# A change to a kernel

A Trainium2 kernel in raw Bass. Each change is traced through the code before it is run; then its result is given, and at the end why.

## The inputs

From the reference program:

~~~python
D_MODEL = 1024
BATCH = 1
SEQ = 1024
DEPTH = 1
DEC_BATCH = 8
DEC_SEQ = 16
PAST_LEN = 512
CHUNK = 64
N_META = 16
HEAD_DIM = 64
FOX_HEADS = 8
SWA_HEADS = 8
SWA_KV_HEADS = 2
WINDOW = 128
WINDOW_CHUNKS = WINDOW // CHUNK
SWA_BUF = min(WINDOW, PAST_LEN)
D_FF = 4 * D_MODEL
ROPE_THETA = 10000.0
Q_BLOCK = 128
EPS = 1e-6
FORGET_BIAS_INIT = 3.0
FOX_W = FOX_HEADS * HEAD_DIM
SWA_QW = SWA_HEADS * HEAD_DIM
SWA_KVW = SWA_KV_HEADS * HEAD_DIM
IN_SIZES = (FOX_W, FOX_W, FOX_W, FOX_HEADS, SWA_QW, SWA_KVW, SWA_KVW, D_MODEL, D_MODEL)
D_IN = sum(IN_SIZES)
kernel_name = "fox_swa_sink_meta_streaming_encoder_step"
_drawn_inputs = setup_inputs
def setup_inputs(seed: int = 0) -> dict:
    key = jax.random.key(seed)
    ks = jax.random.split(key, 20)
    nrm = lambda k, shape, scale: jax.random.normal(k, shape, jnp.float32) * scale
    return {
        'x_prompt': nrm(ks[0], (BATCH, SEQ, D_MODEL), 1.0),
        'x_sample': nrm(ks[1], (DEC_BATCH, DEC_SEQ, D_MODEL), 1.0),
        'cache_fox_k': nrm(ks[2], (DEPTH, DEC_BATCH, PAST_LEN, FOX_HEADS, HEAD_DIM), 1.0),
        'cache_fox_v': nrm(ks[3], (DEPTH, DEC_BATCH, PAST_LEN, FOX_HEADS, HEAD_DIM), 1.0),
        'cache_fox_logf': jax.nn.log_sigmoid(FORGET_BIAS_INIT + nrm(ks[4], (DEPTH, DEC_BATCH, PAST_LEN, FOX_HEADS), 1.0)),
        'cache_swa_k': nrm(ks[5], (DEPTH, DEC_BATCH, SWA_BUF, SWA_KV_HEADS, HEAD_DIM), 1.0),
        'cache_swa_v': nrm(ks[6], (DEPTH, DEC_BATCH, SWA_BUF, SWA_KV_HEADS, HEAD_DIM), 1.0),
        'meta_tokens': nrm(ks[7], (N_META, D_MODEL), 1.0),
        'w_in': nrm(ks[8], (DEPTH, D_MODEL, D_IN), D_MODEL ** -0.5),
        'b_forget': FORGET_BIAS_INIT + nrm(ks[9], (DEPTH, FOX_HEADS), 0.1),
        'attn_sinks': nrm(ks[10], (DEPTH, SWA_HEADS), 0.5),
        'w_o_fox': nrm(ks[11], (DEPTH, FOX_W, D_MODEL), FOX_W ** -0.5),
        'w_o_swa': nrm(ks[12], (DEPTH, SWA_QW, D_MODEL), SWA_QW ** -0.5),
        'w_out': nrm(ks[13], (DEPTH, D_MODEL, D_MODEL), D_MODEL ** -0.5),
        'g_pre_mix': 1.0 + nrm(ks[14], (DEPTH, D_MODEL), 0.05),
        'g_post_mix': 1.0 + nrm(ks[15], (DEPTH, D_MODEL), 0.05),
        'g_pre_mlp': 1.0 + nrm(ks[16], (DEPTH, D_MODEL), 0.05),
        'g_post_mlp': 1.0 + nrm(ks[17], (DEPTH, D_MODEL), 0.05),
        'w_up': nrm(ks[18], (DEPTH, D_MODEL, D_FF), D_MODEL ** -0.5),
        'w_down': nrm(ks[19], (DEPTH, D_FF, D_MODEL), D_FF ** -0.5),
    }
def setup_inputs(seed=0):
    import zlib
    import numpy as np
    out = dict(_drawn_inputs(seed))
    spreads = {}
    factors = {'attn_sinks': 8.0}
    for name, (base, spread) in spreads.items():
        noise = np.random.default_rng([zlib.crc32(name.encode()), seed]).standard_normal(out[name].shape)
        drawn = base * np.exp(spread * noise) if base else spread * noise
        out[name] = __import__('jax').numpy.asarray(drawn.astype(out[name].dtype))
    for name, factor in factors.items():
        out[name] = (out[name] * factor).astype(out[name].dtype)
    return out
~~~

## The kernel

This version passes the check below. Parts that the changes do not touch are left out, as marked.

~~~python
from contextlib import ExitStack
import concourse.bass as bass
from concourse import mybir
P = 128
F32 = mybir.dt.float32
F32R = mybir.dt.float32r
ALU = mybir.AluOpType
ACT = mybir.ActivationFunctionType
AX_X = mybir.AxisListType.X
D = 1024
KT = D // P
META, SEQ, STREAMS, NEW = 16, 1024, 8, 16
PAST, SBUF_WIN = 512, 128
SAMPLE = STREAMS * NEW
TOK = SEQ + SAMPLE
NT = META + TOK
KEYS = META + SEQ
S0 = KEYS
# ... lines 19 to 43 left out
SIDE = 16
# ... lines 45 to 52 left out
FOX_C = [6 + sum(len(fox_chunks(m % 8)) for m in range(n)) for n in range(SIDE + 1)]
FOX_R = [6 + sum(len(fox_rounds(m % 8)) for m in range(n)) for n in range(SIDE + 1)]
FC, FR = FOX_C[SIDE], FOX_R[SIDE]
# ... lines 56 to 61 left out
def layer(nc, I, O, scratch):
    o_scr, sig_scr, h_scr = scratch
    keep = ExitStack()
    with keep:
        def sb(name, shape, dt=F32, ctx=keep):
            return ctx.enter_context(nc.sbuf_tensor(name, shape, dt))
        def sem(name):
            return keep.enter_context(nc.semaphore(name))
# ... lines 70 to 84 left out
        small = sb("small", [P, 160])
        mx, nm, ssum, rinv = small[:, 0:12], small[:, 12:16], small[:, 16:24], small[:, 24:28]
        esink, sinkcur, bf = small[:, 28:32], small[:, 32:34], small[0:8, 34:35]
        sinkb, sinkrow = small[:, 36:44], small[:, 44:45]
        ssq, var, rv, rstd = small[:, 48:60], small[:, 60:72], small[:, 72:84], small[:, 84:96]
        nt1, nt2, ssq2 = small[:, 96:108], small[:, 108:120], small[:, 120:140]
        A = ExitStack()
        cst = sb("cst", [P, C_ALL], ctx=A)
        Xh = sb("Xh", [P, KT * NT], F32R, A)
        Xl = sb("Xl", [P, KT * NT], F32R, A)
        A1 = ExitStack()
        xt = [sb(f"xt{t}", [P, D], ctx=A1) for t in range(10)]
        gpre = sb("gpre", [P, D], ctx=A1)
        junk = sb("junk", [P, D], ctx=A1)
        A1.close()
        A2k = ExitStack()
        qTs = sb("qTs", [P, 4 * P], ctx=A2k)
        kTs = sb("kTs", [P, 4 * P], ctx=A2k)
        vTs = sb("vTs", [P, 4 * P], ctx=A2k)
        qbs = sb("qbs", [P, 4 * P], ctx=A2k)
        kbT = sb("kbT", [P, NT], ctx=A2k)
        vball = sb("vball", [P, 12 * P], ctx=A2k)
        vbs = sb("vbs", [P, P], ctx=A2k)
        lfq = sb("lfq", [8, NT], ctx=A2k)
# ... lines 109 to 122 stand in the diff
        selcur = sb("selcur", [8, 2 * P], ctx=A2)
# ... lines 124 to 144 stand in the diff
        A2k.close()
        A.close()
        Mk = ExitStack()
        Mh = sb("Mh", [P, KT * TOK], F32R, Mk)
        Ml = sb("Ml", [P, KT * TOK], F32R, Mk)
# ... lines 150 to 158 stand in the diff
        wol = sb("wol", [P, 8 * D], F32R, B2)
        gpost = sb("gpost", [P, D], ctx=B2)
        gmlp = sb("gmlp", [P, D], ctx=B2)
        xr = [sb(f"xr{s}", [P, D], ctx=B2) for s in range(2)]
        tb = [sb(f"tb{s}", [P, D], ctx=B2) for s in range(2)]
        jk = sb("jk", [P, D], ctx=B2)
        B2.close()
        B3 = ExitStack()
        Uh = sb("Uh", [P, GRP * TOK], F32R, B3)
        Ul = sb("Ul", [P, GRP * TOK], F32R, B3)
        yacc = sb("yacc", [P, TT * D], ctx=B3)
        dh = sb("dh", [P, GRP * D], F32R, B3)
        dl = sb("dl", [P, GRP * D], F32R, B3)
        B3.close()
        Mk.close()
        E1 = ExitStack()
        hend = sb("hend", [P, TT * D], ctx=E1)
        gend = sb("gend", [P, D], ctx=E1)
        jend = sb("jend", [P, D], ctx=E1)
        E1.close()
        Xh3 = Xh[:, :].rearrange("p (k n) -> p k n", k=KT)
        Xl3 = Xl[:, :].rearrange("p (k n) -> p k n", k=KT)
        Mh3 = Mh[:, :].rearrange("p (k n) -> p k n", k=KT)
        Ml3 = Ml[:, :].rearrange("p (k n) -> p k n", k=KT)
        Oh3 = Oh[:, :].rearrange("p (k n) -> p k n", k=KT)
        Ol3 = Ol[:, :].rearrange("p (k n) -> p k n", k=KT)
        raw_full = [sem(f"raw_full{s}") for s in range(2)]
        w_hi, w_lo = sem("w_hi"), sem("w_lo")
        gemm_done = sem("gemm_done")
        bank_free = [sem(f"bank_free{c}") for c in range(3)]
        tp_full = sem("tp_full")
        tp_free = [sem(f"tp_free{s}") for s in range(2)]
        sc_full, sc_free = sem("sc_full"), sem("sc_free")
        cst_in, cst_r = sem("cst_in"), sem("cst_r")
        x_in = [sem(f"x_in{t}") for t in range(10)]
        g_in, ssq_done, rstd_done, x_chain = sem("g_in"), sem("ssq_done"), sem("rstd_done"), sem("x_chain")
        sq_done, xs_done, x_hi, x_lo = sem("sq_done"), sem("xs_done"), sem("x_hi"), sem("x_lo")
        lf_chain, lf_act, lf_done, lf_out = sem("lf_chain"), sem("lf_act"), sem("lf_done"), sem("lf_out")
        zero_u, zero_s, y_zero, one_set = sem("zero_u"), sem("zero_s"), sem("y_zero"), sem("one_set")
        cur_copied, kv_out, tab_in = sem("cur_copied"), sem("kv_out"), sem("tab_in")
        nm_done, p_done, sum_inv, m_done = sem("nm_done"), sem("p_done"), sem("sum_inv"), sem("m_done")
        pv_done, o_done, o_out = sem("pv_done"), sem("o_done"), sem("o_out")
        es_done, tot_done = sem("es_done"), sem("tot_done")
        gate_1, sig_done, sig_out = sem("gate_1"), sem("sig_done"), sem("sig_out")
        rope_sh, rope_a, rope_b = sem("rope_sh"), sem("rope_a"), sem("rope_b")
        vb_done, kb_out = sem("vb_done"), sem("kb_out")
        swa_cur, q_moved, qk_moved = sem("swa_cur"), sem("q_moved"), sem("qk_moved")
# ... lines 206 to 212 stand in the diff
        g2_in, g3_in, rv_done = sem("g2_in"), sem("g3_in"), sem("rv_done")
        xr_in = [sem(f"xr_in{e}") for e in range(2)]
        dn_full, dn_free = sem("dn_full"), sem("dn_free")
        hT_full, hT_free, h_hi = sem("hT_full"), [sem(f"hT_free{e}") for e in range(2)], sem("h_hi")
        h_done, hn_done, sq_a, sq_b = sem("h_done"), sem("hn_done"), sem("sq_a"), sem("sq_b")
        h_out = [sem(f"h_out{e}") for e in range(2)]
        u_hi, u_sq, u_lo, d_hi, d_lo = sem("u_hi"), sem("u_sq"), sem("u_lo"), sem("d_hi"), sem("d_lo")
        yn_done, y_done, y_out = sem("yn_done"), [sem(f"y_done{e}") for e in range(2)], sem("y_out")
        def cols_of(w, c0, reg=None, step=0):
            v = w.rearrange("(k p) n -> p k n", p=P)
            cs_ = bass.ds(reg * step + c0, P) if step else slice(c0, c0 + P)
            return [(lambda d: d[:, 0:4, :], v[:, 0:4, cs_]), (lambda d: d[:, 4:8, :], v[:, 4:8, cs_])]
        def cols_qb(reg):
            v = I["w_in"].rearrange("(k p) n -> p k n", p=P)
            return [(lambda d, g=g: d[:, :, g * DH:(g + 1) * DH],
                     v[:, :, bass.ds(reg * DH + (COL_QB + g * 4 * DH), DH)]) for g in range(2)]
        def cols_gate(g0, reg=None, step=0):
            return cols_of(I["w_in"], COL_GA + g0 * P, reg, step * P)
        def load(sp, U, parts):
            if not isinstance(U.n, int) or U.n >= 2:
                sp.wait_ge(w_lo, U.n - 1)
            dst = raw[U.slot][:, :].rearrange("p (k n) -> p k n", k=KT)
            for part, src in parts:
# ... lines 236 to 261 left out
        def apart(eng):
            eng.wait_ge(cst_in, 32)
        def at(eng, x):
            return x if isinstance(x, int) else eng.snap(eng.to_reg(x))
        def gemm_wait(eng, U, c):
            eng.wait_ge(gemm_done, U.n * 3 + (c + 1))
# ... lines 268 to 273 left out
        def norm_sp(sp):
            sp.dma_start(ident[:, :], I["cst"][:, C_ID:C_ID + P]).then_inc(cst_in, 16)
            sp.dma_start(cst[:, :], I["cst"]).then_inc(cst_in, 16)
            for t in range(10):
                sp.dma_start(xt[t][0:XROWS[t], :], XSRC[t]).then_inc(x_in[t], 16)
# ... lines 279 to 288 left out
        def norm_act(act):
            act.wait_ge(x_chain, 1)
            for t in range(10):
                act.wait_ge(x_in[t], 16)
# ... lines 293 to 300 left out
            for t in range(10):
                n, c0 = XROWS[t], XCOL[t]
                for h in range(2):
                    act.wait_ge(tp_full, 2 * t + h + 1)
# ... lines 305 to 341 left out
        def norm_pe(pe):
            pe.wait_ge(cst_in, 32)
            for t in range(10):
# ... lines 345 to 351 left out
                for h in range(2):
# ... lines 353 to 357 left out
                    last.then_inc(tp_full, 1)
# ... lines 359 to 362 left out
        class Count:
            def __init__(self, b, per=0, it=0):
                self.slot = b % 2
                self.n = b + per * it if per else b
                self.half = b // 2 + (per // 2) * it if per else b // 2
        def later(base, d):
            return Count(base[0] + d, base[1], base[2])
        def positive(x):
            return not isinstance(x, int) or x > 0
        def round_fill(pe, R, blocks, n=P, m=P):
            if positive(R.half):
                pe.wait_ge(tp_free[R.slot], R.half)
            for j, src in enumerate(blocks):
                last = nc.tensor.transpose(four(tp[R.slot])[0:n, j, 0:m], src, ident[0:m, 0:m])
            last.then_inc(tp_full, 1)
        def round_read(eng, R):
            eng.wait_ge(tp_free[R.slot], R.half + 1)
        def rounds_read(eng, Rs):
            last = [(R.slot, at(eng, R.half + 1)) for R in list({R.slot: R for R in Rs}.values())]
            apart(eng)
            for slot, n in last:
                eng.wait_ge(tp_free[slot], n)
        def chunk_slot(pe, C):
            if positive(C.n) and not (isinstance(C.n, int) and C.n < 2):
                pe.wait_ge(sc_free, C.n - 1)
            return sc[C.slot]
        lz, le, lw_, ll, ld = (t[0:8, 0:NT] for t in (qcur, kcur, nB, nC, ktm))
# ... lines 390 to 393 left out
        def lf_dve(v):
# ... lines 395 to 410 left out
            nc.vector.memset(PT[0][0:8, 0:KEYS], 1.0).then_inc(lf_chain, 1)
            v.wait_ge(lf_chain, 8)
            nc.vector.tensor_tensor_scan(cum_lf[:, 0:KEYS], PT[0][0:8, 0:KEYS], lfq[:, 0:KEYS], 0.0,
# ... lines 414 to 419 left out
        def unit_read(eng, U):
            n = at(eng, U.n + 1)
            apart(eng)
            for c in range(3):
                eng.wait_ge(bank_free[c], n)
# ... lines 425 to 431 left out
        def kv_read(v, U, c, p, dst, first_round):
            if c == 0 and positive(p):
                v.wait_ge(cur_copied, p * 4)
                v.wait_ge(qk_moved, p * 2)
                v.wait_ge(tp_full, p * FR + (FOX_RB - FR + first_round + 3))
# ... lines 437 to 439 left out
        def gate_act(act, U, c, g):
            if c == 0 and positive(g):
                act.wait_ge(sig_out, g * 16)
# ... lines 443 to 451 left out
        def gate_store(sp, g):
            sp.wait_ge(sig_done, g * 3 + 3)
            dst = sig_scr[g * P:g * P + P, :] if isinstance(g, int) else sig_scr[bass.ds(g * P, P), :]
            sp.dma_start(dst, sig[:, :]).then_inc(sig_out, 16)
# ... lines 456 to 476 left out
        FOX_RB = NORM_R
        SWA_RB = FOX_RB + 4 * FR + 4
        SWA_CB = 4 * FC
        SAM_RB, SAM_CB = SWA_RB + 4 * SIDE, SWA_CB + 4 * SIDE
        class Fox:
            fox = True
            def __init__(self, p, it=None):
                self.p = p if it is None else it
                self.it = it
                self.N = self.p * SIDE
            def chunk(self, d):
                return Count(d, FC, self.it) if self.it is not None else Count(FC * self.p + d)
            def round(self, d):
                return Count(FOX_RB + d, FR, self.it) if self.it is not None else Count(FOX_RB + FR * self.p + d)
# ... lines 491 to 494 left out
            def blocks(self, n):
                h, i = divmod(n, 8)
                return [(k, P * j, vcur[0:k, P * j + DH * h:P * j + DH * h + DH])
                        for j, k in enumerate([P] * (i + 1) + [META])]
        class Swa:
            fox = False
            def __init__(self, r, it=None):
                self.p = r if it is None else it
                self.it = it
                self.N = self.p * SIDE + 4 * SIDE
            def chunk(self, d):
                return Count(SWA_CB + d, SIDE, self.it) if self.it is not None else Count(SWA_CB + SIDE * self.p + d)
            def round(self, d):
                return Count(SWA_RB + d, SIDE, self.it) if self.it is not None else Count(SWA_RB + SIDE * self.p + d)
# ... lines 509 to 519 left out
        def item_scores(pe, A_, n):
# ... lines 521 to 523 left out
            for C, a, b in A_.chunks(n):
                bank = chunk_slot(pe, C)
                if A_.fox:
                    diag = b == META + P * (i + 1)
                    last = nc.tensor.matmul(bank[:, 0:b - a], q_, kcur[hp, a:b], start=True, stop=not diag)
# ... lines 529 to 538 left out
        def item_max(v, A_, n):
            h, i = divmod(n, 8)
            ms, us, parts = 3 * (n % 4), u[n % 2], A_.chunks(n)
            full = [at(v, C.n + 1) for C, _, _ in parts]
# ... lines 543 to 546 left out
            v.wait_ge(tp_full, turned)
            if n == 0 and A_.fox:
                v.wait_ge(sc_free, ready)
            if n == 0 and not A_.fox:
                v.wait_ge(swa_cur, ready)
            for j, (C, a, b) in enumerate(parts):
# ... lines 553 to 555 left out
                bias = ckb[h][:, a:b] if A_.fox else cst[:, C_BAND0:C_BAND0 + b] if i == 0 else cst[:, C_BAND:C_BAND + b]
                init = -3e38 if A_.fox else sinkcur[:, h:h + 1]
                nc.vector.tensor_tensor_reduce(us[:, a:b], sc[C.slot][:, 0:b - a], bias, 1.0, init, ALU.subtract,
                                               ALU.max, mx[:, ms + j:ms + j + 1]).then_inc(sc_free, 1)
            v.wait_ge(sc_free, parts[-1][0].n + 1)
# ... lines 561 to 570 left out
        def item_inv(v, A_, n):
            s_ = slice(n % 4, n % 4 + 1)
            v.wait_ge(p_done, A_.N + (n + 1))
            if not A_.fox:
                t_ = slice(4 + n % 4, 5 + n % 4)
                v.wait_ge(es_done, A_.p * SIDE + (n + 1))
                nc.vector.tensor_tensor(ssum[:, t_], ssum[:, s_], esink[:, s_], ALU.add).then_inc(tot_done, 1)
                v.wait_ge(tot_done, A_.p * SIDE + (n + 1))
                s_ = t_
            nc.vector.reciprocal(rinv[:, n % 4:n % 4 + 1], ssum[:, s_]).then_inc(sum_inv, 1)
        def item_turn(pe, A_, n):
            pe.wait_ge(p_done, A_.N + (n + 1))
            bl = A_.blocks(n)
            for R, a, b in A_.rounds(n):
                round_fill(pe, R, [u[n % 2][:, c0:c0 + P] for _, c0, _ in bl[a:b]])
        def item_turned(act, A_, n):
            if positive(A_.N) or n >= 2:
                act.wait_ge(pv_done, A_.N + (n - 1))
            for R, a, b in A_.rounds(n):
                act.wait_ge(tp_full, R.n + 1)
                nc.scalar.activation(PT[n % 2][:, P * a:P * b], tp[R.slot][:, 0:P * (b - a)],
                                     ACT.Copy).then_inc(tp_free[R.slot], 1)
        def item_values(pe, A_, n):
            rounds_read(pe, [R for R, _, _ in A_.rounds(n)])
# ... lines 595 to 597 left out
            for j, (k, _, val) in enumerate(bl):
                last = nc.tensor.matmul(po[:, 0:DH], PT[n % 2][0:k, P * j:P * j + P], val,
                                        start=(j == 0), stop=(j == len(bl) - 1))
            last.then_inc(pv_done, 1)
        def item_out(v, A_, n):
            h, i = divmod(n, 8)
            v.wait_ge(pv_done, A_.N + (n + 1))
# ... lines 605 to 612 left out
        STEPS = SIDE + 3
# ... lines 614 to 616 left out
        def steps_pe(pe, A_, jobs):
            for s in range(STEPS):
                if 0 <= s - 2 < SIDE:
                    item_turn(pe, A_, s - 2)
                if s < SIDE:
# ... lines 622 to 624 left out
                if 0 <= s - 3 < SIDE:
                    item_values(pe, A_, s - 3)
        def steps_act(act, A_, jobs):
            for s in range(STEPS):
                if 0 <= s - 2 < SIDE:
                    item_turned(act, A_, s - 2)
                if s < SIDE:
# ... lines 632 to 634 left out
        def steps_dve(v, A_, jobs):
            for s in range(STEPS):
                if s < SIDE:
                    item_max(v, A_, s)
                if 0 <= s - 1 < SIDE:
                    item_inv(v, A_, s - 1)
                if 0 <= s - 3 < SIDE:
# ... lines 642 to 644 left out
        CKB = [(h, a, b) for h in range(2) for a, b in ((0, 400), (400, 912), (912, KEYS))]
# ... lines 646 to 675 left out
        def fox_turn_kv(pe, S, j):
# ... lines 677 to 679 left out
            round_fill(pe, S.A.round(j), [src[:, c0:c0 + P] for c0 in KVB[4 * (j % 3):4 * (j % 3) + 4]])
        def fox_setup_dve(v, S):
            A_ = S.A
            for U, src, dst in ((S.own[0], nA, qcur), (S.own[1], nB, kcur)):
                unit_read(v, U)
                nc.vector.tensor_copy(dst[:, :], src[:, :]).then_inc(qk_moved, 1)
            for m, (h, a, b) in enumerate(CKB):
                C = A_.chunk(m)
                v.wait_ge(sc_full, C.n + 1)
                nc.vector.tensor_copy(ckb[h][:, a:b], sc[C.slot][:, 0:b - a]).then_inc(sc_free, 1)
        def fox_setup_act(act, S):
            A_ = S.A
            if positive(A_.p):
                act.wait_ge(kv_out, A_.p * 96)
                act.wait_ge(pv_done, A_.N)
            act.wait_ge(lf_done, 1)
            for j in range(6):
                R = A_.round(j)
                dst = vcur if j < 3 else ktm
                w = P * len(KVB[4 * (j % 3):4 * (j % 3) + 4])
                act.wait_ge(tp_full, R.n + 1)
# ... lines 701 to 714 left out
        def fox_store_kv(sp, A_):
            for tm, first, p_out, s_out in ((vcur, 0, "fox_v_p", "fox_v_s"), (ktm, 3, "fox_k_p", "fox_k_s")):
                rounds_read(sp, [A_.round(first + j) for j in range(3)])
                full = part(O[p_out][0:SEQ, :], A_.p, P).rearrange("(j t) n -> t j n", t=P)
                sp.dma_start(full, tm[:, 0:SEQ].rearrange("t (j n) -> t j n", j=8)).then_inc(kv_out, 16)
                sp.dma_start(part(O[p_out][SEQ:KEYS, :], A_.p, P), tm[0:META, SEQ:SEQ + P]).then_inc(kv_out, 16)
                sp.dma_start(part(O[s_out], A_.p, P), tm[:, 9 * P:10 * P]).then_inc(kv_out, 16)
        opair3 = opair[:, :].rearrange("t (i n) -> t i n", i=8)
        def fox_store_o(sp, p):
            sp.wait_ge(o_done, p * SIDE + SIDE)
            sp.dma_start(part(o_scr, p, P).rearrange("(i t) n -> t i n", t=P), opair3).then_inc(o_out, 16)
        def swa_store_o(sp, r):
            sp.wait_ge(o_done, r * SIDE + 5 * SIDE)
            for g in range(2):
                sp.dma_start(part(o_scr, r, DH, FOX_W + g * 4 * DH).rearrange("(i t) n -> t i n", t=P),
# ... lines 730 to 751 left out
        def q_move(v, A_, r):
            ropes, scores = at(v, r * 3 + 5), at(v, A_.chunks(SIDE - 1)[-1][0].n + 1)
# ... lines 754 to 757 left out
        def fox_step_dve(v, S):
            fox_setup_dve(v, S)
            gate_dve(v, S.new[0], 0, S.p)
            def job(j, c):
                def run(e):
# ... lines 763 to 777 left out
                    else:
                        a, b = CHUNK_ALL[c]
                        e.wait_ge(kv_out, 4 * 96)
                        gemm_wait(e, S.new[2], c)
                        nc.vector.tensor_copy(ktm[:, a:b], gb[c][:, 0:b - a]).then_inc(bank_free[c], 1)
# ... lines 783 to 793 left out
        def fox_step_sp(sp, S, qb=None):
# ... lines 795 to 798 left out
            if S.last:
                sp.wait_ge(cur_copied, 4 * 4)
                sp.wait_ge(qk_moved, 4 * 2)
                sp.wait_ge(tp_full, S.A.round(6).n)
# ... lines 803 to 808 left out
        def swa_pre_pe(pe):
# ... lines 810 to 812 left out
            src = [ktm[:, c:c + P] for c in vcols] + [kbT[:, S0 - P:S0], kbT[:, S0:S0 + P]]
            for j in range(3):
                round_fill(pe, Count(SWA_RB - 4 + j), src[4 * j:4 * j + 4])
            R = Count(SWA_RB - 1)
# ... lines 817 to 819 left out
            last.then_inc(tp_full, 1)
        def swa_pre_act(act):
            for j in range(3):
                R = Count(SWA_RB - 4 + j)
                act.wait_ge(tp_full, R.n + 1)
                nc.scalar.activation(vball[:, 512 * j:512 * j + 512], tp[R.slot][:, :], ACT.Copy).then_inc(tp_free[R.slot], 1)
            R = Count(SWA_RB - 1)
            act.wait_ge(tp_full, R.n + 1)
            act.wait_ge(kv_out, 4 * 96)
            act.wait_ge(pv_done, 4 * SIDE)
            nc.scalar.activation(vcur[:, 0:80], tp[R.slot][:, 0:80], ACT.Copy).then_inc(tp_free[R.slot], 1)
        def swa_pre_pool(pool):
            unit_read(pool, Unit(U_PEEL + 2))
            nc.gpsimd.tensor_copy(vbs[:, :], ktm[:, S0:S0 + P]).then_inc(vb_done, 1)
        def swa_pre_sp(sp):
            for j in range(4):
                round_read(sp, Count(SWA_RB - 4 + j))
            for name, b in (("swa_v_p", 8), ("swa_v_s", 9), ("swa_k_p", 10), ("swa_k_s", 11)):
                sp.dma_start(O[name], vball[:, P * b:P * b + P]).then_inc(kb_out, 16)
            sp.dma_start(O["fox_f_p"][0:SEQ, :].rearrange("(j t) h -> t j h", t=P),
                         vcur[:, 0:64].rearrange("t (j h) -> t j h", j=8)).then_inc(kb_out, 16)
            sp.dma_start(O["fox_f_p"][SEQ:KEYS, :], vcur[0:META, 64:72]).then_inc(kb_out, 16)
            sp.dma_start(O["fox_f_s"], vcur[:, 72:80]).then_inc(kb_out, 16)
# ... lines 843 to 901 left out
        def swa_step_sp(sp, S, after=None):
# ... lines 903 to 907 left out
        SAM_ROUNDS = 10
# ... lines 909 to 913 left out
        clf4 = clf[:, :].rearrange("p (b t h) -> p b t h", b=STREAMS, t=4)
        osT3 = osT.rearrange("p (k n) -> p k n", k=8)
        class Sam:
            def __init__(self, it, e):
                self.b = it * 2 + e
                self.e, self.it = e, it
                self.U = Unit(U_SAM + e, 2, it)
                self.U = Unit(U_SAM + e, 2, it)
            def round(self, d):
                return Count(SAM_RB + SAM_ROUNDS * self.e + d, 2 * SAM_ROUNDS, self.it)
            def chunk(self, d):
                return Count(SAM_CB + 2 * self.e + d, 4, self.it)
# ... lines 926 to 928 left out
        def sam_caches(sp, S):
            e = S.e
            sp.wait_ge(sam_free, S.b + 1)
            for dst, src in ((kc, cfk), (vc, cfv)):
                sp.dma_start(dst[e][:, :].rearrange("p (t n) -> p t n", t=4),
                             src[bass.ds(S.b, 1), :, :, :].rearrange("o p t n -> p (o t) n")).then_inc(c_in[e], 16)
            for dst, src in ((kw, csk), (vw, csv)):
                sp.dma_start(dst[e][:, :], src[bass.ds(S.b, 1), :, :].rearrange("o p n -> p (o n)")
                             ).then_inc(c_in[e], 16)
            sp.dma_start(clf[:, 32 * e:32 * e + 32].rearrange("p (t h) -> p t h", t=4),
                         clg[bass.ds(S.b, 1), :, :, :].rearrange("o p t h -> p (o t) h")).then_inc(c_in[e], 16)
        def sam_sp(sp, it):
            for e in range(2):
                S = Sam(it, e)
                last = isinstance(it, int)
                load(sp, ahead(Unit(U_SAM + e, 2, it)), mix_parts(e) if last else cols_gate(10 + e, it, 2))
                if not (last and e):
                    sam_caches(sp, Sam(it, 1) if e == 0 else Sam(it + 1, 0))
                gate_store(sp, S.b + 8)
        def sam_pool(pool, it):
            for e in range(2):
                S = Sam(it, e)
# ... lines 951 to 957 left out
                qz3 = qz[:, :].rearrange("p (j n) -> p j n", j=4)
                qzs4 = qzs[:, :].rearrange("p (r g q) -> p r g q", r=4, g=2)
# ... lines 960 to 969 left out
        def sam_first_pe(pe, S):
            def turn_k(j):
                if j == 0:
                    pe.wait_ge(c_in[S.e], S.it * 80 + 80)
                round_fill(pe, S.round(j), [kc[S.e][:, 512 * t + P * j:512 * t + P * j + P] for t in range(4)])
            gemm(pe, S.U, 0, CHUNK_TOK[0], [lambda j=j: turn_k(j) for j in range(4)])
        def sam_rest_pe(pe, S, following):
                e, U = S.e, S.U
                def turn_f():
                    R = S.round(5)
                    pe.wait_ge(tp_free[R.slot], R.half)
                    for t in range(4):
                        last = nc.tensor.transpose(tp[R.slot][0:8, P * t:P * t + P], clf[:, 32 * e + 8 * t:32 * e + 8 * t + 8], ident[:, :])
                    last.then_inc(tp_full, 1)
                def turn_new(R, ks):
# ... lines 985 to 988 left out
                    last.then_inc(tp_full, 1)
                gemm(pe, U, 1, CHUNK_TOK[1], [lambda: round_fill(pe, S.round(4), [kw[e][:, :]]), turn_f,
# ... lines 991 to 996 left out
                for j in range(4):
                    last = nc.tensor.matmul(bank[:, :], qz[:, P * j:P * j + P], KcT[:, 512 * j:512 * j + 512],
# ... lines 999 to 1003 left out
                for j in range(4):
                    nc.tensor.matmul(bank[:, 0:NEW], qz[:, P * j:P * j + P], kvn[:, NEW * j:NEW * j + NEW],
                                     start=False, stop=(j == 3))
                for a, keys in ((32, kbT[:, 0:META]), (48, KwT[:, :]), (176, kvn[:, 8 * NEW:9 * NEW])):
                    last = nc.tensor.matmul(bank[:, a:a + keys.shape[1]], qzs[:, :], keys, start=True, stop=True)
# ... lines 1009 to 1011 left out
                round_fill(pe, S.round(8), [Ps[:, P * t:P * t + P] for t in range(4)])
                round_fill(pe, S.round(9), [Ps[:, 512:640], Pw[:, 0:P], Pw[:, META:META + P], Pw[:, META + P:META + 2 * P]])
# ... lines 1014 to 1016 left out
                pe.wait_ge(o_done, S.b * 6 + 8 * SIDE)
                for j in range(4):
                    for t in range(4):
                        nc.tensor.matmul(po[:, 32 * j:32 * j + 32], vc[e][:, 512 * t + P * j:512 * t + P * j + P],
# ... lines 1021 to 1024 left out
                nc.tensor.matmul(po[:, P:2 * P], vw[e][:, :], PTs[:, 6 * P:7 * P], start=False, stop=False)
                nc.tensor.matmul(po[:, P:2 * P], vn[:, 4 * P:5 * P], PTs[0:NEW, 7 * P:8 * P],
                                 start=False, stop=True).then_inc(sam_free, 1)
        mxs, nms, sms, tots, invs = (small[:, a:b] for a, b in ((140, 143), (143, 145), (145, 149), (149, 151), (151, 153)))
        def sam_first_act(act, S):
            for j in range(4):
                R = S.round(j)
                act.wait_ge(tp_full, R.n + 1)
                nc.scalar.activation(KcT[:, 512 * j:512 * j + 512], tp[R.slot][:, :], ACT.Copy).then_inc(tp_free[R.slot], 1)
            gate_act(act, S.U, 0, S.b + 8)
        def sam_rest_act(act, S, following):
            for j, dst, src in ((4, KwT[:, :], slice(0, P)), (6, vn[:, 0:512], slice(0, NEW))):
                R = S.round(j)
                act.wait_ge(tp_full, R.n + 1)
# ... lines 1039 to 1041 left out
            nc.scalar.activation(Ps[:, 0:512], sc[0][:, :], ACT.Exp, bias=nms[:, 0:1], accum_out=sms[:, 0:1]).then_inc(sc_free, 1)
            nc.scalar.activation(Ps[:, 512:528], sc[1][:, 0:NEW], ACT.Exp, bias=nms[:, 0:1], accum_out=sms[:, 1:2]).then_inc(s_exp, 1)
            nc.scalar.activation(Pw[:, 0:160], sc[1][:, 32:192], ACT.Exp, bias=nms[:, 1:2], accum_out=sms[:, 2:3]).then_inc(sc_free, 1)
            nc.scalar.activation(sms[:, 3:4], sinkrow, ACT.Exp, bias=nms[:, 1:2]).then_inc(s_exp, 1)
            gate_act(act, S.U, 2, S.b + 8)
            R = S.round(8)
            act.wait_ge(tp_full, R.n + 1)
# ... lines 1049 to 1052 left out
        def sam_rest_dve(v, S, following):
            R = S.round(5)
            v.wait_ge(tp_full, R.n + 1)
# ... lines 1056 to 1062 left out
            R = S.round(7)
            v.wait_ge(tp_full, R.n + 1)
# ... lines 1065 to 1073 left out
            v.wait_ge(sc_free, S.chunk(1).n + 1)
# ... lines 1075 to 1080 left out
            nc.vector.tensor_scalar(Ps[:, 0:528], Ps[:, 0:528], invs[:, 0:1], None, ALU.mult).then_inc(s_scl, 1)
            nc.vector.tensor_scalar(Pw[:, 0:160], Pw[:, 0:160], invs[:, 1:2], None, ALU.mult).then_inc(s_scl, 1)
            gate_dve(v, S.U, 1, S.b + 8)
            R = S.round(9)
            v.wait_ge(tp_full, R.n + 1)
# ... lines 1086 to 1089 left out
            v.wait_ge(sam_free, S.b + 3)
# ... lines 1091 to 1094 left out
                nc.vector.tensor_copy(osT3[hp, 0:4, bass.ds(S.b * NEW, NEW)], pf[hp, :, h, :]).then_inc(o_done, 1)
            for g in range(2):
                for s in range(2):
                    nc.vector.tensor_copy(osT3[DH * s:DH * s + DH, 4 + 2 * g:6 + 2 * g, bass.ds(S.b * NEW, NEW)],
                                          pw[DH * g:DH * g + DH, :, s, g, :]).then_inc(o_done, 1)
        def sam_dve_gate0(v, S):
            gate_dve(v, S.U, 0, S.b + 8)
        def streams(eng, first, rest):
            first(eng, Sam(0, 0))
            with eng.Fori(0, 3) as it:
                rest(eng, Sam(it, 0), Sam(it, 1))
                rest(eng, Sam(it, 1), Sam(it + 1, 0))
            rest(eng, Sam(3, 0), Sam(3, 1))
            rest(eng, Sam(3, 1), None)
        MIX_RB = SAM_RB + 8 * SAM_ROUNDS
        MIX_G = 3 * U_MIX
        OREADY = 8 * SIDE + 6 * STREAMS
        def mix_parts(f, reg=None):
            out = []
            for j, w in enumerate(("w_o_fox", "w_o_swa")):
                v = I[w].rearrange("(k p) n -> p k n", p=P)
                cs_ = slice(f * P, f * P + P) if reg is None else bass.ds(reg * (2 * P) + f * P, P)
                out.append((lambda d, j=j: d[:, 4 * j:4 * j + 4, :], v[:, :, cs_]))
            return out
        def enter_mix(eng):
# ... lines 1120 to 1136 stand in the diff
                nc.scalar.activation(H3[:, 4 * h:4 * h + 4, P * t:P * t + P], four(banks[h]), ACT.Copy).then_inc(sem_hi, 1)
        def split_dve(v, t, H3, L3, banks, sem_hi, free):
            for h in range(2):
                v.wait_ge(sem_hi, 2 * t + h + 1)
                nc.vector.tensor_tensor(L3[:, 4 * h:4 * h + 4, P * t:P * t + P], four(banks[h]),
                                        H3[:, 4 * h:4 * h + 4, P * t:P * t + P].bitcast(F32), ALU.subtract).then_inc(free[h], 1)
        class Mix:
            def __init__(self, it, s):
                self.s, self.f, self.it = s, it * 2 + s, it
                self.U = Unit(U_MIX + s, 2, it)
                self.g = it * 12 + (MIX_G + 6 * s)
                self.used = it * 4 + (U_MIX + 2 * s)
        def mix_pe(pe, M, y, c):
            if y == 0 and c == 0:
                pe.wait_ge(w_lo, M.U.n + 1)
                for h in range(2):
                    pe.wait_ge(tp_free[h], MIX_RB // 2 + 8)
                pe.wait_ge(o_lo, 1)
            pe.wait_ge(bank_free[c], M.used + y)
            a, b = 384 * c, 384 * c + 384
            for k in range(4):
                ws = slice((4 * y + k) * P, (4 * y + k + 1) * P)
                for j, (w_, x_) in enumerate(((wh, Oh3), (wl, Oh3), (wh, Ol3))):
                    last = nc.tensor.matmul(gb[c][:, 0:384], w_[M.U.slot][:, ws], x_[:, 4 * y + k, a:b],
# ... lines 1161 to 1227 left out
        def out_lo(eng, tt, k):
            U = Unit(U_OUT + k)
            eng.wait_ge(wo_hi, k + 1)
# ... lines 1231 to 1294 left out
        def stored(eng):
            eng.wait_ge(h_out[0], 16 * (TT // 2 + 1))
            eng.wait_ge(h_out[1], 16 * (TT // 2))
# ... lines 1298 to 1416 left out
        def end_sp(sp):
            sp.wait_ge(gemm_done, OUT_G + 12 * NGRP)
            stored(sp)
            sp.dma_start(gend[:, :], I["g_post_mlp"].to_broadcast([P, D])).then_inc(g3_in, 16)
            for t in range(TT):
                sp.dma_start(hend[:, D * t:D * t + D], h_scr[P * t:P * t + P, :]).then_inc(x_in[t], 16)
            for t in range(TT):
                sp.wait_ge(y_done[t % 2], t // 2 + 1)
                sp.dma_start(yrows[t], yacc[:, D * t:D * t + D]).then_inc(y_out, 16)
            sp.wait_ge(y_out, 16 * TT)
        def end_act(act):
            for t in range(TT):
                act.wait_ge(dn_free, DB + 18 * (NGRP - 1) + 2 * t + 2)
                if t:
                    act.wait_ge(sq_b, TT + t)
                nc.scalar.activation(jend[:, :], yacc[:, D * t:D * t + D], ACT.Square,
                                     accum_out=stat[:, 32 + t:33 + t]).then_inc(sq_b, 1)
            act.wait_ge(rv_done, 2 * TT + 1)
            nc.scalar.activation(stat[:, 62:71], stat[:, 52:61], ACT.Sqrt).then_inc(sq_done, 1)
        def end_dve(v):
            v.wait_ge(sq_b, 2 * TT)
            norm_var(v, stat[:, 32:41], stat[:, 42:51], stat[:, 52:61])
            v.wait_ge(sq_done, 2 * TT + 2)
            norm_newton(v, stat[:, 62:71], stat[:, 42:51], stat[:, 72:81])
            v.wait_ge(g3_in, 16)
            for t in range(TT):
                yt, ht = yacc[:, D * t:D * t + D], hend[:, D * t:D * t + D]
# ... lines 1444 to 1462 stand in the diff
            load(sp, Unit(2), cols_of(I["w_in"], COL_KA))
            load(sp, Unit(3), cols_of(I["w_in"], COL_VA))
            load(sp, Unit(4), cols_gate(0))
            load(sp, Unit(5), cols_of(I["w_in"], COL_QA + P))
            fox_step_sp(sp, FoxStep(0))
            fox_step_sp(sp, FoxStep(1))
            fox_step_sp(sp, FoxStep(2), cols_of(I["w_in"], COL_KB))
            fox_step_sp(sp, FoxStep(3), cols_qb(1))
# ... lines 1471 to 1489 stand in the diff
                    load(sp, ahead(M.U), mix_parts(2 + s, it))
                    sp.wait_ge(m_lo, M.f * 3 + 3)
                    sg_load(sp, s, 2 + s, it)
            out_sp(sp)
            with sp.Fori(0, NGRP) as g:
                mlp_sp(sp, g)
            end_sp(sp)
        @block.scalar
        def _(act):
            norm_act(act)
            hi(act, Unit(2))
            lf_act_(act)
            for c in range(3):
                q_read(act, Unit(1), c, 0)
            for n in (3, 4, 5):
                hi(act, Unit(n))
            fox_step_act(act, FoxStep(0))
            with act.Fori(1, 3) as it:
                fox_step_act(act, FoxStep(None, it))
            fox_step_act(act, FoxStep(3))
            swa_pre_act(act)
            with act.Fori(0, 3) as it:
                swa_step_act(act, SwaStep(None, it))
# ... lines 1513 to 1515 left out
            enter_mix(act)
            for t in range(8):
                split_act(act, t, Oh3, MIX_RB, tp, tp_full, o_hi, 0)
# ... lines 1519 to 1551 left out
        def _(v):
# ... lines 1553 to 1570 left out
            enter_mix(v)
# ... lines 1572 to 1591 left out
            v.wait_ge(y_zero, 1)
            v.sem_inc(u_lo, U_B)
            with v.Fori(0, NGRP) as g:
                for j in range(GRP):
                    for c in range(3):
                        mlp_up_dve(v, g, j, c)
                for t in range(TT):
                    for h in range(2):
                        mlp_down_dve(v, g, t, h)
            end_dve(v)
        @block.gpsimd
        def _(pool):
            for n in range(2):
                lo(pool, Unit(n))
            pool.wait_ge(tp_full, NORM_R)
            pool.wait_ge(tp_free[1], NORM_R // 2)
            for s in range(2):
                nc.gpsimd.memset(u[s][:, :], 0.0).then_inc(zero_u, 1)
            for n in range(2, 6):
                lo(pool, Unit(n))
            fox_step_pool(pool, FoxStep(0))
            with pool.Fori(1, 3) as it:
                fox_step_pool(pool, FoxStep(None, it))
            fox_step_pool(pool, FoxStep(3))
# ... lines 1616 to 1624 stand in the diff
                sam_pool(pool, it)
            def mix_step(M, more):
                for c in range(3):
                    mix_pool(pool, M, c)
                if more:
                    lo(pool, ahead(M.U))
            with pool.Fori(0, 3) as it:
                for s in range(2):
                    mix_step(Mix(it, s), True)
            for s in range(2):
                mix_step(Mix(3, s), False)
            for k in range(0, 8, 2):
                out_lo(pool, nc.gpsimd.tensor_tensor, k)
            for t in range(TT):
                out_pool(pool, t)
            pool.sem_inc(d_lo, 1)
            with pool.Fori(0, NGRP) as g:
                mlp_lo(pool, g, 0, 0)
                mlp_lo(pool, g, 1, 0)
                mlp_lo(pool, g, 0, 1)
                for j in range(GRP):
                    if j + 2 < GRP:
                        mlp_lo(pool, g, j + 2, 0)
                    if j + 1 < GRP:
                        mlp_lo(pool, g, j + 1, 1)
            end_pool(pool)
        @block.tensor
        def _(pe):
            norm_pe(pe)
            for n in (1, 2, 3):
                for c in range(3):
                    gemm(pe, Unit(n), c, CHUNK_ALL[c])
            pe.wait_ge(cst_r, 2)
            pe.wait_ge(zero_u, 2)
            fox_step_pe(pe, FoxStep(0))
            with pe.Fori(1, 3) as it:
# ... lines 1661 to 1670 stand in the diff
            with pe.Fori(0, 4) as it:
                for s in range(2):
                    mix_tile_pe(pe, Mix(it, s))
            out_pe(pe, (0, 1))
            for t in range(2, TT):
                out_pe(pe, (t,))
                out_turn(pe, t - 2)
            out_turn(pe, TT - 2)
            out_turn(pe, TT - 1)
            with pe.Fori(0, NGRP) as g:
                for j in range(GRP):
                    for c in range(3):
                        mlp_up_pe(pe, g, j, c)
                for t in range(TT):
                    for h in range(2):
                        mlp_down_pe(pe, g, t, h)
def tables():
    import numpy as np
    cst = np.zeros((P, C_ALL), np.float32)
    row = np.arange(P)
    cst[:, C_ID:C_ID + P] = np.eye(P, dtype=np.float32)
    cst[:, C_MASK:C_MASK + P] = np.where(row[None, :] <= row[:, None], 0.0, -BIG)
    band = np.zeros((P, META + 2 * P), np.float32)
    band[P // 2:, META:META + 64] = BIG
# ... lines 1695 to 1711 left out
_OUTS = [("y_prompt", (1, SEQ, D)), ("y_sample", (STREAMS, NEW, D)),
         ("fox_k_p", (1, 1, KEYS, HEADS, DH)), ("fox_v_p", (1, 1, KEYS, HEADS, DH)), ("fox_f_p", (1, 1, KEYS, HEADS)),
# ... lines 1714 to 1717 left out
def kernel(**inputs):
# ... lines 1719 to 1722 left out
    arrays, I = {}, {}
# ... lines 1724 to 1726 left out
        I[name] = nc.dram_tensor(f"in_{name}", a.shape, F32, kind="ExternalInput").ap()
    for name in ("w_in", "w_o_fox", "w_o_swa", "w_out", "w_up", "w_down"):
        I[name] = I[name].rearrange("o k n -> (o k) n")
# ... lines 1730 to 1734 left out
    scratch = [nc.dram_tensor(n, s, F32, kind="Internal").ap()
               for n, s in (("o_scr", (SEQ, D)), ("sig_scr", (2 * D, TOK)), ("h_scr", (TOK, D)))]
    layer(nc, I, O, scratch)
    r = run(nc, [arrays], core_ids=[0])
    return tuple(r.results[0][f"out_{name}"] for name, _ in _OUTS)
~~~

## The check

Each version is built for the chip and then run in the instruction-level simulator with its race detector on. The run must end, and the outputs must be finite and agree with the reference within bounds. A version can fail by a data race, a semaphore race, a deadlock, NaN or inf, wrong values, a read of memory that it has not written, or a refusal by the build. The simulator fills memory that was never written with NaN and refuses most reads of bytes that still belong to an earlier tile. The race detector takes semaphore waits and drains, with what follows from them, as order. Queue order serves between TensorE's matmuls and transposes, except in the row-tile case below; on another engine it does not order a compute instruction's write after an earlier compute instruction's read, whatever the distance. It also counts as data races, when nothing orders them, two engines on one PSUM bank and 32-partition quadrant, reads included; two matmuls from different row tiles of one tiling mode into one bank and quadrant; and two Pool instructions in which different Q7 cores both read or both write the same 16 partitions, the cores being counted from each operand's start partition. A wait on an engine's compute instruction covers its earlier compute instructions. Most reads of SBUF or PSUM bytes last written under another tensor's name are refused, padding included.

## Change 1, to the kernel above

~~~diff
--- before.py
+++ after.py
@@ -109,14 +109,14 @@
         cum_lf = sb("cum_lf", [8, KEYS], ctx=A2k)
         sig = sb("sig", [P, TOK], ctx=A2k)
         A2 = ExitStack()
+        ckb = [sb(f"ckb{h}", [P, KEYS], ctx=A2) for h in range(2)]
+        kcur = sb("kcur", [P, NT], ctx=A2)
+        vcur = sb("vcur", [P, 10 * P], ctx=A2)
+        ktm = sb("ktm", [P, 10 * P], ctx=A2)
         nA = sb("nA", [P, NT], ctx=A2)
         nB = sb("nB", [P, NT], ctx=A2)
         nC = sb("nC", [P, NT], ctx=A2)
         qcur = sb("qcur", [P, NT], ctx=A2)
-        kcur = sb("kcur", [P, NT], ctx=A2)
-        vcur = sb("vcur", [P, 10 * P], ctx=A2)
-        ktm = sb("ktm", [P, 10 * P], ctx=A2)
-        ckb = [sb(f"ckb{h}", [P, KEYS], ctx=A2) for h in range(2)]
         u = [sb(f"u{s}", [P, 9 * P], ctx=A2) for s in range(2)]
         PT = [sb(f"PT{s}", [P, 9 * P], ctx=A2) for s in range(2)]
         opair = sb("opair", [P, SEQ], ctx=A2)
@@ -124,21 +124,22 @@
         sh = osT_rl[:, 0:400]
         A2.close()
         A3 = ExitStack()
-        kc = [sb(f"kc{s}", [P, 4 * 512], ctx=A3) for s in range(2)]
-        vc = [sb(f"vc{s}", [P, 4 * 512], ctx=A3) for s in range(2)]
-        kw = [sb(f"kw{s}", [P, P], ctx=A3) for s in range(2)]
-        vw = [sb(f"vw{s}", [P, P], ctx=A3) for s in range(2)]
+        kc, vc, kw, vw = ([None, None] for _ in range(4))
+        for e in range(2):
+            kc[e], vc[e] = sb(f"kc{e}", [P, 4 * 512], ctx=A3), sb(f"vc{e}", [P, 4 * 512], ctx=A3)
+            kw[e], vw[e] = sb(f"kw{e}", [P, P], ctx=A3), sb(f"vw{e}", [P, P], ctx=A3)
+            if e == 0:
+                clf = sb("clf", [P, 2 * 32], ctx=A3)
+                qz = sb("qz", [P, 640], ctx=A3)
+                qzs = sb("qzs", [P, P], ctx=A3)
         KcT = sb("KcT", [P, 4 * 512], ctx=A3)
         KwT = sb("KwT", [P, P], ctx=A3)
-        qz = sb("qz", [P, 640], ctx=A3)
-        qzs = sb("qzs", [P, P], ctx=A3)
         kvn = sb("kvn", [P, 10 * NEW], ctx=A3)
         vn = sb("vn", [NEW, 5 * P], ctx=A3)
         Ps = sb("Ps", [P, 5 * P], ctx=A3)
         Pw = sb("Pw", [P, 272], ctx=A3)
         PTs = sb("PTs", [P, 8 * P], ctx=A3)
         one8 = sb("one8", [8, 512], ctx=A3)
-        clf = sb("clf", [P, 2 * 32], ctx=A3)
         lf16 = sb("lf16", [8, NEW], ctx=A3)
         cs = sb("cs", [8, 528], ctx=A3)
         A3.close()
@@ -150,9 +151,11 @@
         B1 = ExitStack()
         Oh = sb("Oh", [P, KT * TOK], F32R, B1)
         Ol = sb("Ol", [P, KT * TOK], F32R, B1)
-        ot = [sb(f"ot{s}", [P, D], ctx=B1) for s in range(2)]
         sga = [sb(f"sga{s}", [P, TOK], ctx=B1) for s in range(2)]
         sgb = [sb(f"sgb{s}", [P, TOK], ctx=B1) for s in range(2)]
+        ot = [None] + [sb(f"ot{s}", [P, D], ctx=B1) for s in (1, 2)]
+        sb("beyond_sample", [P, 800], ctx=B1)
+        ot[0] = sb("ot0", [P, D], ctx=B1)
         B1.close()
         B2 = ExitStack()
         woh = sb("woh", [P, 8 * D], F32R, B2)
@@ -206,7 +209,6 @@
         c_in = [sem(f"c_in{e}") for e in range(2)]
         sam_free, s_stage, s_cs, s_red = sem("sam_free"), sem("s_stage"), sem("s_cs"), sem("s_red")
         s_exp, s_sum, s_scl = sem("s_exp"), sem("s_sum"), sem("s_scl")
-        o_in = [sem(f"o_in{e}") for e in range(2)]
         sg_in = [sem(f"sg_in{e}") for e in range(2)]
         o_hi, o_lo, m_sum, m_hi, m_lo = sem("o_hi"), sem("o_lo"), sem("m_sum"), sem("m_hi"), sem("m_lo")
         wo_hi, wo_lo = sem("wo_hi"), [sem(f"wo_lo{e}") for e in range(2)]
@@ -1120,17 +1122,17 @@
             eng.wait_ge(gemm_done, MIX_G)
             eng.wait_ge(o_done, OREADY)
         def mix_load(sp, f):
-            if f >= 2:
-                sp.wait_ge(tp_full, MIX_RB + 2 * (f - 1))
-            sp.dma_start(ot[f % 2][:, :], o_scr[P * f:P * f + P, :]).then_inc(o_in[f % 2], 16)
+            if f >= 3:
+                sp.wait_ge(tp_full, MIX_RB + 2 * (f - 2))
+            sp.dma_start(ot[f % 3][:, :], o_scr[P * f:P * f + P, :]).then_inc(x_in[f], 16)
         def sg_load(sp, s, f, reg=None):
             for dst, base in ((sga, 0), (sgb, D)):
                 rows = slice(base + f * P, base + f * P + P) if reg is None else bass.ds(reg * (2 * P) + (base + f * P), P)
                 sp.dma_start(dst[s][:, :], sig_scr[rows, :]).then_inc(sg_in[s], 16)
         def split_o_pe(pe, t):
-            pe.wait_ge(o_in[t % 2], 16 * (t // 2 + 1))
+            pe.wait_ge(x_in[t], 32)
             for h in range(2):
-                round_fill(pe, Count(MIX_RB + 2 * t + h), [ot[t % 2][:, P * (4 * h + j):P * (4 * h + j) + P] for j in range(4)])
+                round_fill(pe, Count(MIX_RB + 2 * t + h), [ot[t % 3][:, P * (4 * h + j):P * (4 * h + j) + P] for j in range(4)])
         def split_act(act, t, H3, rb, banks, sem_full, sem_hi, n0):
             for h in range(2):
                 act.wait_ge(sem_full, rb + 2 * t + h + 1)
@@ -1444,19 +1446,26 @@
                 nc.vector.scalar_tensor_tensor(yt, yt, stat[:, 62 + t:63 + t], gend[:, :], ALU.mult, ALU.mult).then_inc(yn_done, 1)
                 if t % 2:
                     v.wait_ge(yn_done, t + 1)
-                    v.wait_ge(x_in[t], 32)
+                    v.wait_ge(x_in[t], 48 if t < 8 else 32)
                     nc.vector.tensor_tensor(yt, yt, ht, ALU.add).then_inc(y_done[1], 1)
         def end_pool(pool):
             for t in range(0, TT, 2):
                 yt, ht = yacc[:, D * t:D * t + D], hend[:, D * t:D * t + D]
                 pool.wait_ge(yn_done, t + 1)
-                pool.wait_ge(x_in[t], 32)
+                pool.wait_ge(x_in[t], 48 if t < 8 else 32)
                 nc.gpsimd.tensor_tensor(yt, yt, ht, ALU.add).then_inc(y_done[0], 1)
         block = keep.enter_context(nc.Block())
         def attention_done(eng):
             eng.wait_ge(kb_out, 16 * 7)
             eng.wait_ge(o_out, 16 * 12)
             eng.wait_ge(swa_cur, 8)
+        def fox_buffers_free(eng):
+            eng.wait_ge(kb_out, 16 * 7)
+            eng.wait_ge(kv_out, 16 * 24)
+            eng.wait_ge(vb_done, 1)
+            eng.wait_ge(tp_full, SWA_RB)
+            eng.wait_ge(pv_done, 4 * SIDE)
+            eng.wait_ge(sc_free, SWA_CB)
         @block.sync
         def _(sp):
             norm_sp(sp)
@@ -1471,19 +1480,21 @@
             swa_pre_sp(sp)
             swa_step_sp(sp, SwaStep(0))
             swa_step_sp(sp, SwaStep(1))
+            fox_buffers_free(sp)
+            sam_caches(sp, Sam(0, 0))
             swa_step_sp(sp, SwaStep(2), cols_gate(8))
             swa_step_sp(sp, SwaStep(3))
             attention_done(sp)
-            sam_caches(sp, Sam(0, 0))
+            mix_load(sp, 0)
             with sp.Fori(0, 3) as it:
                 sam_sp(sp, it)
             sam_sp(sp, 3)
+            enter_mix(sp)
+            for f in range(1, 8):
+                mix_load(sp, f)
             sp.wait_ge(sig_out, 16 * 16)
-            enter_mix(sp)
-            for f in range(8):
-                mix_load(sp, f)
-                if f < 2:
-                    sg_load(sp, f, f)
+            sg_load(sp, 0, 0)
+            sg_load(sp, 1, 1)
             with sp.Fori(0, 3) as it:
                 for s in range(2):
                     M = Mix(it, s)
@@ -1616,9 +1627,12 @@
             swa_pre_pool(pool)
             with pool.Fori(0, 3) as it:
                 swa_step_pool(pool, SwaStep(None, it))
+            fox_buffers_free(pool)
+            for t_ in (qz, qzs):
+                nc.gpsimd.memset(t_[:, :], 0.0).then_inc(zero_s, 1)
             swa_step_pool(pool, SwaStep(3))
             attention_done(pool)
-            for t_ in (qz, qzs, Ps, Pw):
+            for t_ in (Ps, Pw):
                 nc.gpsimd.memset(t_[:, :], 0.0).then_inc(zero_s, 1)
             pool.wait_ge(zero_s, 4)
             with pool.Fori(0, 4) as it:
@@ -1661,10 +1675,10 @@
                 fox_step_pe(pe, FoxStep(None, it))
             fox_step_pe(pe, FoxStep(3))
             swa_pre_pe(pe)
+            pe.sem_inc(sam_free, 2)
             with pe.Fori(0, 3) as it:
                 swa_step_pe(pe, SwaStep(None, it))
             swa_step_pe(pe, SwaStep(3))
-            pe.sem_inc(sam_free, 2)
             streams(pe, sam_first_pe, sam_rest_pe)
             for t in range(8):
                 split_o_pe(pe, t)
~~~

### Trace

1. The diff in order:
   - A2: `ckb`, `kcur`, `vcur`, `ktm` move to the front of the group.
   - A3: stream 0's `kc`, `vc`, `kw`, `vw`, then `clf`, `qz`, `qzs`, move to the front; stream 1's buffers follow.
   - B1: `ot` grows to three buffers, with `ot[0]` behind an 800-column pad.
   - Semaphores: `o_in` goes, and `x_in[f]` serves instead.
   - `mix_load` and `split_o_pe`: modulo 3, wait `x_in[t]` for 32.
   - `end_dve` and `end_pool`: wait 48 for t < 8.
   - New `fox_buffers_free`, on sync and Pool.
   - Sync: `sam_caches(Sam(0, 0))` moves before SWA step 2, `mix_load(sp, 0)` before the streams, and the `sig_out` wait behind the loads of `ot`.
   - Pool: the `qz`, `qzs` memsets move before SWA step 3.
   - TensorE: `pe.sem_inc(sam_free, 2)` moves before the SWA steps.

2. A2 and A3 overlap, in fp32 columns from their common base. A2: `ckb0` 0-1040, `ckb1` 1040-2080, `kcur` 2080-3248, `vcur` 3248-4528, `ktm` 4528-5808, `nA` from 5808. A3: `kc0` 0-2048, `vc0` 2048-4096, `kw0` to 4224, `vw0` to 4352, `clf` to 4416, `qz` to 5056, `qzs` to 5184, `kc1` from 5184. The early bytes end at 5184, below `nA`, so only the five named tensors lie under them.

3. Are those five idle when `fox_buffers_free` passes? `ckb` is read by `item_max` for Fox items, each chunk giving one `sc_free`, and `SWA_CB = 4 * FC` covers them. The score matmuls on `kcur` precede those reads. `vcur` feeds the value matmuls (`pv_done` 4*16 = 64) and the `fox_f` stores (`kb_out`: 4 + 3 = 7 DMAs, 112). The `kv_out` stores are 4*6 = 24 DMAs, 384. `ktm` is read by TensorE up to round `SWA_RB` and by Pool's `vbs` copy (`vb_done`). No printed access in the SWA steps touches them, though the step bodies are partly left out.

4. `sam_free`: stream 0 waits for 1 and stream 1 for 2. Both come from the moved `sem_inc`, and later increments come from TensorE in the same order. DVE's `S.b + 3` still needs a stream's real matmul. The early load of stream 0 is therefore admitted, and nothing cycles: sync waits only on Fox work and on Pool's `vbs` copy, which precedes its SWA steps. This count holds.

5. `c_in[0]` no longer carries `attention_done` for stream 0. Columns: `KcT` 9536-11584 lies over `qcur` and `u0`; ScalarE writes it after a `tp_full` from TensorE, which covers TensorE's earlier reads. `cs` is 14976-15504, and `opair` is 15088-16112. `opair` is read by the last `swa_store_o` DMA, whose end is `o_out` 192. Does DVE wait on that before writing `cs`? Formerly round 5 followed `c_in`, which followed `attention_done` on sync. Now the `c_in[0]` that `turn_f` needs comes from the early load. The DVE lines near (1056 to 1062, and 1553 to 1570) are left out, so this stays a possible race, not a proven one.

6. `x_in` counts: `norm_sp` gives 16, `mix_load` brings x_in[0..7] to 32, and `end_sp` to 48; x_in[8] reaches 32. The first reads waited for 16 long before. For the reuse of `ot[0]` at f = 3, the wait is `MIX_RB + 2`, both rounds of t = 0. f = 7 waits `MIX_RB + 10`, the end of t = 4, which used slot 1. These counts close.

7. `ot[0]` placement, from the base of `cst`: Mh and Ml take 18432, Oh and Ol reach 36864, `sga` and `sgb` reach 41472, `ot1` and `ot2` reach 43520, and the pad reaches 44320. A3 ends at C_ALL + 18688 + 8240 + 15504 = C_ALL + 42432. `ot[0]` clears it if C_ALL is at most 1888; that constant is left out, as are totals for the capacity sum.

8. The moved `sig_out` wait. Formerly sync executed `sp.wait_ge(sig_out, 16 * 16)` before any `mix_load`, so each `ot` arrival implied that gate 15's store had finished reading `sig`. Where is `sig`? It is the last tensor of A2k: C_ALL + 18688 + 7088 = C_ALL + 25776, to C_ALL + 26928. Oh is 18432-27648, Ol 27648-36864. So `sig` lies under Oh, or across Oh and Ol, for any plausible C_ALL. Its 1152 columns equal one k-row of Oh or Ol, so it meets every token block t of some k.

9. Who writes there, and behind what? `split_act` writes `H3[:, 4*h:4*h+4, P*t:P*t+P]`, with Oh3, after `enter_mix(act)` and `tp_full`. `enter_mix` holds two waits, `gemm_done` and `o_done`. TensorE reaches the rounds through `pe.wait_ge(x_in[t], 32)`. For t = 0 that load was issued before the streams. For t = 1..7 it is issued after `gate_store(sp, 15)` is issued, not finished.

10. Does another wait bring in the last `sig_out`? `gate_act` waits `g * 16`, at g = 15 only 240, the end of store 14. `o_done` and `gemm_done` come from DVE and TensorE, and neither sees the store. Sync's wait for 256 now stands after f = 7 and guards only the `sg_load`s. The Trainium skill's DMA page says completion is not FIFO per issuing engine, and the `ot` load for t = 0 is issued before the last store, so its arrival says nothing about that store. The store's read of `sig` and ScalarE's write of Oh (or DVE's of Ol) are left unordered.

11. Ranking: the `sig` overlap follows from printed lines and exists on every schedule, since the detector goes by order and not by timing. The `cs` over `opair` overlap is possible and of the same class. No deadlock was found. Reads of old bytes are unlikely, since each buffer of A3 and `ot` is written under its own name first. The forecast is a data race between the last gate store and the split of O.

Verdict before the run: it fails with a data race (chance of passing: 10 in 100).

### Result

The version failed with a data race.

~~~text
RaceCondition: Single-core race (core 0)
WRITE(Ol) without proper synchronization with prior op READ(sig) that updates sig_out to 256, but this WRITE only waited on sig_out >= 240. The prior op is SDMA packets on HWDGE queue of SP (qSPDynamicHW) engines 0,1,2,3,4,5,6,7,8,9,10,11,12,13,14,15 (#198 on engine 0).
Prior Instruction I-403 :  SP DMACopy wait:S[sig_done]>=48 out=[dt.float32@sig_scr_set+2211840:[[1152, 128], [1, 1152]]] in=[dt.float32@sig_set:[[1152, 128], [1, 1152]]] queue=qSPDynamicHW mode=Copy oob_is_err=True cce_op=AluOpType.bypass single_packet=False ant_dge_precooked=True  update:S[sig_out]+=16
Current Instruction I-4911 : DVE TensorTensor wait:S[o_hi]>=1 out=[dt.float32r@Ol_set:[[9216, 128], [1152, 4], [1, 128]]] in=[dt.float32@tp0_set:[[512, 128], [1, 512]], dt.float32@Oh_set:[[9216, 128], [1152, 4], [1, 128]]] op=AluOpType.subtract  update:S[tp_free0]++1
~~~

## Trying a fix

Steps 8 to 10 found this fault. `READ(sig)` is I-403, the sixteenth gate store, which lifts `sig_out` to 256; `WRITE(Ol)` is I-4911 on DVE, the t = 0, h = 0 subtraction, ordered only to 240. Both split engines need 256; waiting there leaves sync's early loads intact.

~~~diff
--- before.py
+++ after.py
@@ -1526,4 +1526,5 @@
             streams(act, sam_first_act, sam_rest_act)
             enter_mix(act)
+            act.wait_ge(sig_out, 16 * 16)
             for t in range(8):
                 split_act(act, t, Oh3, MIX_RB, tp, tp_full, o_hi, 0)
@@ -1581,4 +1582,5 @@
             streams(v, sam_dve_gate0, sam_rest_dve)
             enter_mix(v)
+            v.wait_ge(sig_out, 16 * 16)
             for t in range(8):
                 split_dve(v, t, Oh3, Ol3, tp, o_hi, tp_free)
~~~

ScalarE and DVE now wait for all sixteen stores before they write `Oh` and `Ol`. The last store needs only `sig_done` 48, reached inside the streams, so no cycle appears. No later increment of `sig_out` exists, and sync still loads `ot` early. The `cs` over `opair` doubt remains, but the run passed the streams without reporting it. A later fault in left-out mix lines is the main risk. Chance of passing: 84 in 100.

The patched version passed the check.

The run confirms that the reported race is gone and shows no other; the patched version was not run on a chip. The patch cures the fault and keeps the early `ot` loads. "Both split engines need 256" is too strong of the waits: `split_dve` waits on `sem_hi`, raised by ScalarE's copy, so ScalarE's wait already orders DVE's split. DVE's was not tested alone. "needs only" omits sync's earlier waits, such as `w_lo` in `load`.

## Why change 1 failed

A count short of the full completion count does not show that a DMA is finished: the Trainium skill's DMA page gives the rule, and the message shows the writer ordered to 240 where the last store needs 256. Before the change, sync's wait for all sixteen stores stood ahead of every `mix_load`, so each `ot` arrival, and each transpose, copy and subtraction behind it, carried that knowledge.

On a chip the store could carry `Ol` values into `sig_scr` if it ran late; that is likely rare, and not run.

The trace in hindsight. The forecast was right. Steps 8 to 10 decided it. Step 8 left open which tensor lies over `sig`, since C_ALL is not printed; the message names `Ol`. Step 5's doubt about `cs` over `opair` rested on left-out lines. In the patched version the new waits come after the streams, so they add no order there, and that version passed with the early load kept: the simulator found no such race. Step 7's `ot[0]` clearance also rested on C_ALL; the pass shows that the build accepts the space and that no conflict was reported. Step 3 relied partly on left-out SWA bodies, and the pass reports no race there. Step 4 says too little with "sync waits only on Fox work and on Pool's `vbs` copy": `tp_full` at `SWA_RB` and `kb_out` at 112 also wait for the rounds and stores of the SWA preparation. These come before the SWA steps too, so its finding of no cycle stands.

To carry over. When a wait on a DMA's completion is moved later, list every later write to the DMA's source bytes and every later read or write of its destination bytes, under whatever tensor name, and check that each is still ordered after the full count by some path.
